# A change to a kernel

A Trainium2 kernel in Tile. Each change is traced through the code before it is run; then its result is given, and at the end why.

## The inputs

From the reference program:

~~~python
D_MODEL = 1024
BATCH = 1
SEQ = 512
DEPTH = 2
A_HEADS = 4
A_HEAD_DIM = 64
A_WIDTH = A_HEADS * 2 * A_HEAD_DIM
Q_BLOCK = 128
B_WIDTH = 512
B_GROUPS = 4
B_GROUP_DIM = B_WIDTH // B_GROUPS
B_CHUNK = 128
C_HEADS = 8
C_HEAD_DIM = 64
C_WIDTH = C_HEADS * C_HEAD_DIM
C_PATTERNS = ((128, 1), (512, 4), (2048, 16))
C_BLOCK = 128
N_BRANCH = 3
BRANCH_WIDTH = 512
IN_COLS = 4 * A_WIDTH + 3 * B_WIDTH + 4 * C_WIDTH + N_BRANCH * D_MODEL
ROPE_THETA = 500000.0
ROPE_FRAC = 4
EPS = 1e-6
kernel_name = 'hybrid_diffattn_sgu_dilated_gated_merge'
_drawn_inputs = setup_inputs
def setup_inputs(seed: int = 0) -> dict:
    key = jax.random.key(seed)
    ks = jax.random.split(key, 16)
    f32 = jnp.float32
    x = jax.random.normal(ks[0], (BATCH, SEQ, D_MODEL), f32)
    positions = jnp.broadcast_to(jnp.arange(SEQ, dtype=jnp.int32)[None, :], (BATCH, SEQ))
    norm_g = 1.0 + 0.05 * jax.random.normal(ks[1], (DEPTH, D_MODEL), f32)
    w_in = jax.random.normal(ks[2], (DEPTH, D_MODEL, IN_COLS), f32) * D_MODEL ** -0.5
    lam_q1 = 0.1 * jax.random.normal(ks[3], (DEPTH, A_HEAD_DIM), f32)
    lam_k1 = 0.1 * jax.random.normal(ks[4], (DEPTH, A_HEAD_DIM), f32)
    lam_q2 = 0.1 * jax.random.normal(ks[5], (DEPTH, A_HEAD_DIM), f32)
    lam_k2 = 0.1 * jax.random.normal(ks[6], (DEPTH, A_HEAD_DIM), f32)
    subln_g = 1.0 + 0.05 * jax.random.normal(ks[7], (DEPTH, 2 * A_HEAD_DIM), f32)
    sgu_ln_g = 1.0 + 0.05 * jax.random.normal(ks[8], (DEPTH, B_WIDTH), f32)
    sgu_ln_b = 0.02 * jax.random.normal(ks[9], (DEPTH, B_WIDTH), f32)
    sgu_w = jax.random.normal(ks[10], (DEPTH, B_GROUPS, B_CHUNK, B_CHUNK), f32) * B_CHUNK ** -0.5
    sgu_b = 1.0 + 0.1 * jax.random.normal(ks[11], (DEPTH, B_GROUPS, B_CHUNK), f32)
    w_branch = jax.random.normal(ks[12], (DEPTH, N_BRANCH, BRANCH_WIDTH, D_MODEL), f32) * BRANCH_WIDTH ** -0.5
    w_out = jax.random.normal(ks[13], (DEPTH, D_MODEL, D_MODEL), f32) * (2.0 * D_MODEL) ** -0.5
    final_g = 1.0 + 0.05 * jax.random.normal(ks[14], (D_MODEL,), f32)
    return {'x': x, 'positions': positions, 'norm_g': norm_g, 'w_in': w_in,
            'lam_q1': lam_q1, 'lam_k1': lam_k1, 'lam_q2': lam_q2, 'lam_k2': lam_k2,
            'subln_g': subln_g, 'sgu_ln_g': sgu_ln_g, 'sgu_ln_b': sgu_ln_b,
            'sgu_w': sgu_w, 'sgu_b': sgu_b, 'w_branch': w_branch, 'w_out': w_out,
            'final_g': final_g}
def setup_inputs(seed=0):
    import zlib
    import numpy as np
    out = dict(_drawn_inputs(seed))
    spreads = {}
    factors = {'lam_q1': 2.984,
     'lam_k1': 3.338,
     'lam_q2': 3.522,
     'subln_g': 4.694,
     'sgu_ln_g': 8.0,
     'sgu_ln_b': 28.677,
     'sgu_b': 2.706}
    for name, (base, spread) in spreads.items():
        noise = np.random.default_rng([zlib.crc32(name.encode()), seed]).standard_normal(out[name].shape)
        drawn = base * np.exp(spread * noise) if base else spread * noise
        out[name] = __import__('jax').numpy.asarray(drawn.astype(out[name].dtype))
    for name, factor in factors.items():
        out[name] = (out[name] * factor).astype(out[name].dtype)
    return out
~~~

## The kernel

This version passes the check below.

~~~python
import math
from functools import partial
from contextlib import ExitStack, contextmanager
import concourse.bass as bass
import concourse.tile as tile
from concourse import mybir
from concourse._compat import with_exitstack
from concourse.masks import make_identity
F32 = mybir.dt.float32
F32R = mybir.dt.float32r
BF16 = mybir.dt.bfloat16
I32 = mybir.dt.int32
AF = mybir.ActivationFunctionType
ALU = mybir.AluOpType
AX = mybir.AxisListType
PSUM = bass.MemoryType.PSUM
P = 128
D = 1024
S = 512
DEPTH = 2
KC = D // P
EPS = 1e-6
BIG = 3.0e38
GELU_C = math.sqrt(2.0 / math.pi)
C_AQ, C_AK, C_AV, C_AZ = 0, 512, 1024, 1536
C_U, C_VB, C_BZ = 2048, 2560, 3072
C_CQ, C_CK, C_CV, C_CZ = 3584, 4096, 4608, 5120
C_GL = 5632
BR_A, BR_B, BR_C = 0, 1, 2
RAWB = 2
PRIO = 300
LOMOD = 5
FIRST_G = 32
FILLS = 25
STEPS = ((0, 1), (2,), (3,))
PAIRS = (("q", 0, "k", 0), ("z", 0, "q", 1), ("k", 1, "z", 1), ("q", 2, "k", 2), ("z", 2, "q", 3), ("k", 3, "z", 3))
NEEDS = ((0,), (1, 2), (3,), (4, 5))
NEEDS_Z = (1, 2, 4, 5)
EIGHT = {("pp", br, i) for br in (BR_A, BR_C) for i in range(6) if (br, i) != (BR_C, 5)}
EIGHT |= {("bz2", 0), ("bz2", 2), ("gl2", BR_B, 0)}
def plan():
    start = [("vb",), ("val", BR_A), ("val", BR_C), ("mix",), ("pp", BR_A, 0)]
    a = [("pp", BR_A, 1), ("pp", BR_A, 2), ("u2", 0)] + [("pp", BR_A, i) for i in range(3, 6)] + [("vbn",), ("u2", 2), ("bz2", 0), ("pp", BR_C, 0)]
    c = [("pp", BR_C, i) for i in range(1, 6)] + [("bz2", 2)]
    gl = [("gl2", n, d) for d in (0, 2, 4, 6) for n in (BR_B, BR_A, BR_C)]
    pb = [("pb", n, d) for d in (0, 2, 4, 6) for n in (BR_B, BR_A, BR_C)]
    end = gl[:1] + [("after", "C"), ("sgu",)] + gl[1:2]
    for i in range(12):
        end += [pb[i], ("pb", pb[i][1], pb[i][2] + 1)] + gl[i + 2 : i + 3]
    return start + a + [("after", "A")] + c + end + [("out",)]
COLS = {BR_A: (C_AQ, C_AK, C_AV, C_AZ), BR_C: (C_CQ, C_CK, C_CV, C_CZ)}
def pair_units(it, a, b):
    return [("T", a), ("T", b)] if it in EIGHT else [("S", a, b)]
def item_units(it):
    kind = it[0]
    if kind in ("vb", "val"):
        c = C_VB if kind == "vb" else C_AV if it[1] == BR_A else C_CV
        return [("M", c, k) for k in range(4)]
    if kind in ("u2", "bz2"):
        c = C_U if kind == "u2" else C_BZ
        return pair_units(it, c + it[1] * P, c + it[1] * P + P)
    if kind == "pp":
        cols = dict(zip("qkvz", COLS[it[1]]))
        a, i, b, j = PAIRS[it[2]]
        c = cols[a] + i * P, cols[b] + j * P
        return pair_units(it, *c)
    if kind == "gl2":
        c = C_GL + it[1] * D + it[2] * P
        return pair_units(it, c, c + P)
    if kind == "pb":
        return [("B", it[1], it[2] // 2)] if it[2] % 2 == 0 else []
    if kind == "out":
        return [("O", e) for e in range(8)]
    return []
GROUPS = [u for it in plan() for u in item_units(it)]
UNITS = [u for g in GROUPS for u in ([("T", g[1]), ("T", g[2])] if g[0] == "S" else [g])]
NU = len(UNITS)
NSLOT = 6
@with_exitstack
def hybrid_kernel(ctx: ExitStack, tc, xT, posr, wpack, tabs, cvec, pvec, rvec, lamv, sguw, outT):
    nc = tc.nc
    V, A, G, T = nc.vector, nc.scalar, nc.gpsimd, nc.tensor
    SE = (G, V, G, G)
    def pool(name, bufs=1, **kw):
        return ctx.enter_context(tc.tile_pool(name=name, bufs=bufs, **kw))
    const = pool("const")
    wp = pool("wp")
    per = pool("per")
    att = pool("att")
    tmp = pool("tmp")
    sm = pool("sm", bufs=4)
    dr = pool("dr", space=bass.MemoryType.DRAM)
    pj_p = pool("pj", bufs=2, space=PSUM)
    s_p = pool("s", bufs=2, space=PSUM)
    to_p = pool("to", bufs=4, space=PSUM)
    def t2k(tag, bufs=2, dt=F32, name=None):
        return tmp.tile([P, S], dt, tag=tag, bufs=bufs, name=name or tag)
    def t4k(tag, bufs, dt=F32, name=None):
        return att.tile([P, 2, S], dt, tag=tag, bufs=bufs, name=name or tag)
    def ps_pj():
        return pj_p.tile([P, S], F32, tag="pj", name="ps_pj")
    def ps_s():
        return s_p.tile([P, S], F32, tag="s", name="ps_s")
    def ps_to():
        return to_p.tile([P, S], F32, tag="to", name="ps_to")
    raws, slots = {}, []
    newest = [None, None]
    @contextmanager
    def behind_weights():
        with tc.issue_after(newest[0]), tc.issue_after(newest[1]):
            yield
    made, used, loaded, split_up = [0], [0], [0], [0]
    def load():
        while loaded[0] < min(split_up[0] + RAWB, NU * DEPTH):
            raws[loaded[0]] = raw = wp.tile([P, 1024], F32, tag="raw", bufs=RAWB, name="raw")
            nc.sync.dma_start(out=raw, in_=wpack[loaded[0]])
            loaded[0] += 1
    def load_half(u, i):
        if i == 0:
            raws[u] = wp.tile([P, 1024], F32, tag="raw", bufs=RAWB, name="raw")
            loaded[0] += 1
        nc.sync.dma_start(out=raws[u][:, i * S : i * S + S], in_=wpack[u, :, i * S : i * S + S])
    def slot(src, dst=None):
        if dst is None:
            made[0] += 1
            hi = wp.tile([P, S], F32R, tag="whi", bufs=NSLOT, name="whi")
            lo = wp.tile([P, S], F32R, tag="wlo", bufs=NSLOT - 1, name="wlo")
        else:
            hi, lo = dst
        on_g = made[0] % LOMOD == 0 and made[0] > FIRST_G
        with tc.high_priority(offset=PRIO):
            newest[0] = A.activation(out=hi, in_=src, func=AF.Copy).ins
            r = (G if on_g else V).tensor_tensor(out=lo, in0=src, in1=hi.bitcast(F32), op=ALU.subtract)
            if not on_g:
                newest[1] = r.ins
        slots.append((hi, lo))
    def weights():
        for l in range(DEPTH):
            for g in GROUPS:
                u = split_up[0]
                load()
                if g[0] == "S":
                    r1, r2 = raws.pop(u), raws.pop(u + 1)
                    a11, a12, a21, a22 = r1[:, :S], r1[:, S:], r2[:, :S], r2[:, S:]
                    t12, t34 = t4k("pr", 2, name="t12"), t4k("pr", 2, name="t34")
                    s1, s2, s3, s4 = t12[:, 0, :], t12[:, 1, :], t34[:, 0, :], t34[:, 1, :]
                    slot(a11)
                    yield
                    slot(a12)
                    yield
                    slot(a22)
                    with tc.high_priority(offset=PRIO):
                        SE[0].tensor_tensor(out=s1, in0=a21, in1=a22, op=ALU.add)
                        SE[1].tensor_tensor(out=s2, in0=s1, in1=a11, op=ALU.subtract)
                        SE[2].tensor_tensor(out=s3, in0=a11, in1=a21, op=ALU.subtract)
                        SE[3].tensor_tensor(out=s4, in0=a12, in1=s2, op=ALU.subtract)
                    split_up[0] += 2
                    load()
                    yield
                    for src in (s2, s3, s1, s4):
                        slot(src)
                        yield
                    continue
                raw = raws.pop(u)
                for i in range(2):
                    dst = None
                    if g[0] == "O" and g[1] >= KC // 2 and l == DEPTH - 1:
                        k = 2 * g[1] + i - KC
                        dst = xh[:, k, :], xl[:, k, :]
                    slot(raw[:, i * S : i * S + S], dst)
                    if i == 1:
                        split_up[0] += 1
                        load()
                    yield
    wgen = weights()
    def ahead(n=NSLOT):
        while made[0] - used[0] < n:
            if next(wgen, 0) == 0:
                return
    def take(n):
        while len(slots) < n:
            next(wgen)
        out = slots[:n]
        del slots[:n]
        return out
    def spent(n):
        used[0] += n
        ahead()
    one = const.tile([P, 1], F32, name="one")
    V.memset(one, 1.0)
    A.activation(out=one, in_=one, func=AF.Copy)
    pv = const.tile([P, 42], F32, name="pv")
    nc.scalar.dma_start(out=pv, in_=pvec)
    ng = pv[:, 0:16].rearrange("p (l k) -> p l k", l=DEPTH)
    fg = pv[:, 16:24]
    ln = pv[:, 26:42].rearrange("p (l i g) -> p l i g", l=DEPTH, i=2)
    cv = const.tile([P, 12], F32, name="cv")
    posi = const.tile([P, 32], I32, name="posi")
    tab = const.tile([P, 2, S], F32, name="tab")
    xh = per.tile([P, KC, S], F32R, name="xh")
    xl = per.tile([P, KC, S], F32R, name="xl")
    mh = per.tile([P, 4, 4, 256], F32R, name="mh")
    ml = per.tile([P, 4, 4, 256], F32R, name="ml")
    class X:
        def __init__(self, first=False):
            self.first = first
            self.h = att.tile([P, KC, S], F32R, tag="vs", name="xuh")
            self.l = []
            self.f = []
            self.ss = t2k("ob", name="ssum")
        def raw(self, kc):
            if kc % 2 == 0:
                self.f.append(t4k(("pth", "ptl")[kc // 4], 3, name="xf"))
            return self.f[kc // 2][:, kc % 2, :]
        def take(self, kc, l):
            xf = self.f[kc // 2][:, kc % 2, :]
            if kc % 2 == 0:
                self.l.append(t4k(("kh", "q")[kc // 4], 2, F32R, name="xul"))
            xl_ = self.l[kc // 2][:, kc % 2, :]
            A.activation(out=self.h[:, kc, :], in_=xf, func=AF.Copy, scale=ng[:, l, kc : kc + 1])
            V.scalar_tensor_tensor(
                out=xl_, in0=xf, scalar=ng[:, l, kc : kc + 1], in1=self.h[:, kc, :].bitcast(F32), op0=ALU.mult,
                op1=ALU.subtract,
            )
            self.square(kc)
        def square(self, kc, c=slice(0, S), part=False):
            xf = self.f[kc // 2][:, kc % 2, c]
            if kc == 0:
                A.activation(out=self.ss[:, c], in_=xf, func=AF.Square)
            else:
                sq = t2k("t1", name="sq")
                A.activation(out=sq[:, c], in_=xf, func=AF.Square)
                if part and kc == KC - 1:
                    self.sq = sq
                    return
                (V if kc == KC - 1 or self.first or c.start else G).tensor_tensor(out=self.ss[:, c], in0=self.ss[:, c], in1=sq[:, c], op=ALU.add)
        def pair(self, kc):
            return self.h[:, kc, :], self.l[kc // 2][:, kc % 2, :]
    x0 = X(True)
    for kc in range(KC):
        nc.sync.dma_start(out=x0.raw(kc), in_=xT[kc])
        if kc < 4:
            load_half(kc // 2, kc % 2)
    ident = const.tile([P, P], F32, name="ident")
    make_identity(nc, ident)
    ones = const.tile([P, P], F32, name="ones")
    V.memset(ones, 1.0)
    mhalf = const.tile([P, 4], F32, name="mhalf")
    V.memset(mhalf, -0.5)
    cosr = const.tile([P, S], F32, name="cosr")
    sinr = const.tile([P, S], F32, name="sinr")
    neglam = const.tile([P, DEPTH], F32, name="neglam")
    sg = const.tile([P, DEPTH], F32, name="sg")
    def tables():
        nc.scalar.dma_start(out=cv, in_=cvec)
        nc.scalar.dma_start(out=posi, in_=posr)
        G.memset(cosr, 1.0)
        G.memset(sinr, 0.0)
        r32 = t2k("ob", name="r32")
        hl = sm.tile([P, 2, 32], F32R, tag="r32", bufs=1, name="r32r")
        t, k = (t2k("sh", name="turn")[:, :320] for _ in range(2))
        ang, turns, kk, sn, nsn, cs, m = (r32[:, 32 * i : 32 * i + 32] for i in range(7))
        M0, M1 = 1.5 * 2.0**23, 1.5 * 2.0**35
        V.tensor_copy(out=ang, in_=posi)
        V.tensor_scalar(out=ang, in0=ang, scalar1=cv[:, 0:1], scalar2=None, op0=ALU.mult)
        V.tensor_copy(out=hl[:, 0, :], in_=ang)
        V.tensor_tensor(out=hl[:, 1, :], in0=ang, in1=hl[:, 0, :].bitcast(F32), op=ALU.subtract)
        def frac(t, k, mg):
            G.tensor_scalar(out=k, in0=t, scalar1=mg, scalar2=mg, op0=ALU.add, op1=ALU.subtract)
            G.tensor_tensor(out=t, in0=t, in1=k, op=ALU.subtract)
        G.tensor_tensor(
            out=t.rearrange("p (a j c) -> p a j c", a=2, j=5),
            in0=hl.bitcast(F32).unsqueeze(2).to_broadcast([P, 2, 5, 32]),
            in1=cv[:, 2:12].rearrange("p (a j) -> p a j", a=2).unsqueeze(3).to_broadcast([P, 2, 5, 32]), op=ALU.mult,
        )
        frac(t, k, M1)
        frac(t, k, M0)
        V.tensor_reduce(out=turns, in_=t.rearrange("p (i c) -> p c i", i=10), axis=AX.X, op=ALU.add)
        frac(turns, kk, M0)
        A.activation(out=sn, in_=turns, func=AF.Sin, scale=2.0 * math.pi)
        G.tensor_scalar(out=nsn, in0=sn, scalar1=-1.0, scalar2=None, op0=ALU.mult)
        V.scalar_tensor_tensor(out=m, in0=turns, scalar=-1.0, in1=turns, op0=ALU.mult, op1=ALU.max)
        A.activation(out=cs, in_=m, func=AF.Sin, scale=-2.0 * math.pi, bias=cv[:, 1:2])
        trig = dr.tile([3, 8, S], F32, name="trig")
        for i, t in enumerate((cs, nsn, sn)):
            nc.sync.dma_start(out=trig[i].rearrange("f (g j) -> (f g) j", j=32), in_=t)
        for b in (0, 64):
            for r in (0, 8):
                nc.sync.dma_start(out=cosr[b + r : b + r + 8, :], in_=trig[0])
                nc.sync.dma_start(out=sinr[b + r : b + r + 8, :], in_=trig[1 + r // 8])
    def lambdas():
        nc.sync.dma_start(out=tab, in_=tabs)
        lam_in = t2k("z", 5, name="lam_in")
        nc.sync.dma_start(out=lam_in, in_=lamv.partition_broadcast(P))
        l4 = lam_in.rearrange("p (l q t d) -> p l q t d", l=DEPTH, q=2, t=2)
        lp = t2k("z", 5, name="lp")
        lpv = lp[:, : DEPTH * 2 * 64].rearrange("p (l q d) -> p l q d", l=DEPTH, q=2)
        le = const.tile([P, DEPTH * 2], F32, name="le")
        lam_init = [0.8 - 0.6 * math.exp(-0.3 * l) for l in range(DEPTH)]
        for l in range(DEPTH):
            V.tensor_tensor(out=lpv[:, l], in0=l4[:, l, :, 0, :], in1=l4[:, l, :, 1, :], op=ALU.mult)
            V.tensor_reduce(out=le[:, 2 * l : 2 * l + 2], in_=lpv[:, l], axis=AX.X, op=ALU.add)
        A.activation(out=le, in_=le, func=AF.Exp)
        for l in range(DEPTH):
            nl = neglam[:, l : l + 1]
            V.tensor_tensor(out=nl, in0=le[:, 2 * l + 1 : 2 * l + 2], in1=le[:, 2 * l : 2 * l + 1], op=ALU.subtract)
            V.tensor_scalar(out=nl, in0=nl, scalar1=-lam_init[l], scalar2=None, op0=ALU.add)
            V.tensor_scalar(
                out=sg[:, l : l + 1], in0=pv[:, 24 + l : 25 + l], scalar1=0.5 * (1.0 - lam_init[l]), scalar2=None,
                op0=ALU.mult,
            )
    tables()
    for kc in range(KC):
        x0.take(kc, 0)
        if kc % 2 == 1:
            ahead(min(NSLOT, kc + 1))
    ahead()
    def rms_sum(sqs):
        n = sqs[0].shape[-1] // P
        ps = ps_s()
        for b in range(n):
            for i, sq in enumerate(sqs):
                T.matmul(
                    ps[:, b : b + 1], lhsT=sq[:, b * P : (b + 1) * P], rhs=ones[:, 0:1], start=i == 0,
                    stop=i == len(sqs) - 1,
                )
        ro = sm.tile([P, 4], F32, tag="ro", name="ro")[:, :n]
        V.tensor_scalar(out=ro, in0=ps[:, :n], scalar1=1.0 / D, scalar2=EPS, op0=ALU.mult, op1=ALU.add)
        rp = sm.tile([P, 4], F32, tag="rp", bufs=2, name="rp")[:, :n]
        G.tensor_tensor(out=rp, in0=ro, in1=mhalf[:, :n], op=ALU.pow)
        return rp
    def rms_spread(rp):
        n = rp.shape[-1]
        dg = t2k("ob", name="dg")[:, : n * P]
        V.tensor_tensor(
            out=dg.rearrange("p (b j) -> p b j", b=n), in0=ident.unsqueeze(1).to_broadcast([P, n, P]),
            in1=rp.unsqueeze(2).to_broadcast([P, n, P]), op=ALU.mult,
        )
        bc = ps_s()[:, : n * P]
        T.matmul(bc, lhsT=ones, rhs=dg, start=True, stop=True)
        return bc
    def mm3(ps, wh, wl, mh, ml, first, last):
        T.matmul(ps, lhsT=wh, rhs=mh, start=first, stop=False)
        T.matmul(ps, lhsT=wh, rhs=ml, start=False, stop=False)
        T.matmul(ps, lhsT=wl, rhs=mh, start=False, stop=last)
    def split(dst_h, dst_l, src, e=V):
        A.activation(out=dst_h, in_=src, func=AF.Copy)
        e.tensor_tensor(out=dst_l, in0=src, in1=dst_h.bitcast(F32), op=ALU.subtract)
    def proj_T(ps, src):
        for i, (wh, wl) in enumerate(take(2)):
            wh, wl = (w.rearrange("p (k c) -> p k c", k=4) for w in (wh, wl))
            for k in range(4):
                kc = 4 * i + k
                mm3(ps, wh[:, k, :], wl[:, k, :], *src(kc), kc == 0, kc == KC - 1)
                if k == 3:
                    spent(1)
                yield 0.65
    def proj_M(banks, src, at):
        for k2 in range(4):
            for i, (wh, wl) in enumerate(take(2)):
                kc = 2 * k2 + i
                mh_, ml_ = src(kc)
                for tb in range(4):
                    ts = slice(tb * P, (tb + 1) * P)
                    T.matmul(banks[tb], lhsT=mh_[:, ts], rhs=wh, start=kc == 0, stop=False)
                    T.matmul(banks[tb], lhsT=ml_[:, ts], rhs=wh, start=False, stop=False)
                    T.matmul(banks[tb], lhsT=mh_[:, ts], rhs=wl, start=False, stop=kc == KC - 1)
                    if tb == 3:
                        spent(1)
                    yield 0.65
                if kc in at:
                    at[kc]()
    def xs(kc):
        return xh[:, kc, :], xl[:, kc, :]
    swap = list(range(8, 16)) + list(range(0, 8)) + list(range(16, 32))
    def rope(z, out):
        sh = t2k("ob", name="rsh")
        V.stream_shuffle(out=sh, in_=z, mask=swap)
        V.tensor_tensor(out=out, in0=z, in1=cosr, op=ALU.mult)
        G.tensor_tensor(out=sh, in0=sh, in1=sinr, op=ALU.mult)
        G.tensor_tensor(out=out, in0=out, in1=sh, op=ALU.add)
        return out
    def silu2(ps, z=None):
        if z is None:
            z = t2k("z", 5)
        th = t2k("z", 5, name="th")
        A.activation(out=th, in_=ps, func=AF.Tanh, scale=0.5)
        V.scalar_tensor_tensor(out=z, in0=th, scalar=1.0, in1=ps, op0=ALU.add, op1=ALU.mult)
        return z
    def gelu2(z, out):
        n = z.shape[-1]
        w = t2k("t1", name="gw")[:, :n]
        th = t2k("z", 5, name="gth")[:, :n]
        A.activation(out=w, in_=z, func=AF.Square)
        V.scalar_tensor_tensor(out=w, in0=w, scalar=1.0 / 0.044715, in1=z, op0=ALU.add, op1=ALU.mult)
        A.activation(out=th, in_=w, func=AF.Tanh, scale=0.044715 * GELU_C)
        V.scalar_tensor_tensor(out=out, in0=th, scalar=1.0, in1=z, op0=ALU.add, op1=ALU.mult)
    HALF = (slice(0, 64), slice(64, 128))
    LT, RT = slice(0, 256), slice(256, 512)
    def mixes(blocks):
        for h in range(2):
            b11, b12, b21, b22 = blocks(h)
            def t2(tag, bufs=2):
                return t2k(tag, bufs, name="tm").rearrange("p (k c) -> p k c", k=2)
            m1, m2, m3, m4 = t2("t1"), t2("ob"), t2("sh"), t2("z", 5)
            V.tensor_tensor(out=m1, in0=b12, in1=b11, op=ALU.subtract)
            G.tensor_tensor(out=m3, in0=b22, in1=b12, op=ALU.subtract)
            V.tensor_tensor(out=m2, in0=b22, in1=m1, op=ALU.subtract)
            G.tensor_tensor(out=m4, in0=b21, in1=m2, op=ALU.subtract)
            for i, m in enumerate((m1, m2, m3, m4)):
                split(mh[:, i, 2 * h : 2 * h + 2, :], ml[:, i, 2 * h : 2 * h + 2, :], m)
    def seven(bank=ps_to):
        def prod(src):
            ((wh, wl),) = take(1)
            wh, wl = (w.rearrange("p (k c) -> p k c", k=4) for w in (wh, wl))
            ps = bank()[:, :256]
            for k in range(4):
                mm3(ps, wh[:, k, :], wl[:, k, :], *src(k), k == 0, k == 3)
                if k == 3:
                    spent(1)
                yield 0.325
            return ps
        def quarter(i, c):
            return lambda k: (xh[:, 4 * i + k, c], xl[:, 4 * i + k, c])
        def mixed(i):
            return lambda k: (mh[:, i, k, :], ml[:, i, k, :])
        z1, z2 = (t2k("z", 5, name="zs") for _ in range(2))
        ea, eb = t2k("sh", name="ea"), t2k("t1", name="eb")
        e1, e2, e3, e4 = ea[:, LT], ea[:, RT], eb[:, LT], eb[:, RT]
        def add(out, ps, o, e=V):
            e.tensor_tensor(out=out, in0=ps, in1=o, op=ALU.add)
        p = yield from prod(quarter(0, LT))
        A.activation(out=e1, in_=p, func=AF.Copy)
        p = yield from prod(quarter(1, LT))
        add(z1[:, LT], p, e1)
        p = yield from prod(mixed(3))
        A.activation(out=z2[:, LT], in_=p, func=AF.Copy)
        p = yield from prod(mixed(1))
        add(e2, p, e1)
        p = yield from prod(mixed(2))
        add(e3, p, e2)
        add(z2[:, LT], z2[:, LT], e3, G)
        p = yield from prod(mixed(0))
        add(e4, p, e2)
        add(z2[:, RT], p, e3)
        p = yield from prod(quarter(1, RT))
        add(z1[:, RT], p, e4)
        return z1, z2
    def layer(l, xu, parts):
        last = l == DEPTH - 1
        done = set()
        qk = {}
        val = {}
        mg = []
        yhl = {}
        ny = {}
        sgu, norm = {}, {}
        def new_y(name="yf"):
            return att.tile([P, 4, S], F32, tag="yf", bufs=3, name=name)
        def i_vb():
            sgu["vb"] = vb = new_y("vb")
            sgu["uz"] = [t4k(t, 3, name="uz") for t in ("pth", "ptl")]
            st = sm.tile([P, 4, 6], F32, tag="st", bufs=1, name="st")
            def norm_sum():
                norm["rst"] = rms_sum([xu.ss])
            def spread():
                bc = rms_spread(norm["rst"])
                norm["rbc"] = rbc = t2k("sh", name="rbc")
                A.activation(out=rbc, in_=bc, func=AF.Copy)
            banks = [ps_to() for _ in range(4)]
            yield from proj_M(banks, xu.pair, {1: norm_sum, 4: spread})
            mv = sm.tile([P, 4, 2], F32, tag="mv", bufs=1, name="mv")
            rv = sm.tile([P, 4, 1], F32, tag="rv", bufs=1, name="rv")
            sgu["norm"] = st, mv, rv
            for tb in range(4):
                A.activation(out=vb[:, tb, :], in_=banks[tb], func=AF.Copy, scale=norm["rst"][:, tb : tb + 1])
        def prepare(kc):
            xsc = xu.f[kc // 2][:, kc % 2, :]
            st, mv, rv = sgu["norm"]
            tb = kc // 2
            o = sgu["vb"][:, tb, :]
            with behind_weights():
                V.scalar_tensor_tensor(
                    out=xsc, in0=xsc, scalar=ng[:, l, kc : kc + 1], in1=norm["rbc"], op0=ALU.mult, op1=ALU.mult
                )
                if kc % 2:
                    gelu2(o, o)
                    V.bn_stats(out=st[:, tb, :], in_=o)
                    V.bn_aggr(out=mv[:, tb, :], in_=st[:, tb : tb + 1, :])
                if kc == KC - 1:
                    V.tensor_scalar(out=rv, in0=mv[:, :, 1:2], scalar1=4.0 * EPS, scalar2=None, op0=ALU.add)
                    G.tensor_tensor(out=rv[:, :, 0], in0=rv[:, :, 0], in1=mhalf, op=ALU.pow)
        def split_x(kc):
            with behind_weights():
                split(xh[:, kc, :], xl[:, kc, :], xu.f[kc // 2][:, kc % 2, :])
                if l == 0 and kc == KC - 1:
                    lambdas()
        def i_mix():
            def blocks(h):
                a, b = xu.f[h], xu.f[2 + h]
                return a[:, :, LT], a[:, :, RT], b[:, :, LT], b[:, :, RT]
            with behind_weights():
                mixes(blocks)
            return
            yield
        def pair(it, use, bank=ps_pj):
            if it not in EIGHT:
                z = yield from seven(bank)
            for i in range(2):
                if it in EIGHT:
                    ps = ps_pj()
                    yield from proj_T(ps, xs)
                    use(i, ps, False)
                else:
                    use(i, z[i], True)
        def i_after(name):
            while name not in done:
                yield 1e6
        def i_u2(g):
            yield from pair(("u2", g), lambda i, z, own: gelu2(z, sgu["uz"][g // 2][:, i, :]))
        def i_vbn():
            vb = sgu["vb"]
            _, mv, rv = sgu["norm"]
            nb = sm.tile([P, 4], F32, tag="nb", bufs=1, name="nb")
            V.scalar_tensor_tensor(out=nb, in0=mv[:, :, 0], scalar=-1.0, in1=rv[:, :, 0], op0=ALU.mult, op1=ALU.mult)
            for tb in range(4):
                A.activation(
                    out=vb[:, tb, :], in_=vb[:, tb, :], func=AF.Identity, scale=rv[:, tb, :], bias=nb[:, tb : tb + 1]
                )
            return
            yield
        def i_bz2(g):
            def use(i, z, own):
                uz = sgu["uz"][g // 2][:, i, :]
                G.tensor_tensor(out=uz, in0=uz, in1=silu2(z, z if own else None), op=ALU.mult)
            yield from pair(("bz2", g), use)
        def i_sgu():
            vb, uz = sgu["vb"], sgu["uz"]
            sgw = [att.tile([P, S], F32, tag="kl", bufs=2, name="sgw") for _ in range(2)]
            nc.scalar.dma_start(out=sgw[0], in_=rvec[l : l + 1, :].partition_broadcast(P))
            nc.scalar.dma_start(out=sgw[1], in_=sguw[l])
            t = att.tile([P, 2, 4, S], F32R, tag="vs", name="yB")
            yhl[BR_B] = [[t[:, 0, 0:2], t[:, 0, 2:4]], [t[:, 1, 0:2], t[:, 1, 2:4]]]
            wc = sgw[1].rearrange("p (g t) -> p g t", g=4)
            G.affine_select(
                out=wc, in_=wc, pattern=[[0, 4], [1, P]], base=0, channel_multiplier=-1, compare_op=ALU.is_ge,
                fill=0.0,
            )
            pw = ps_s()
            T.matmul(pw, lhsT=ones, rhs=sgw[1], start=True, stop=True)
            add = t2k("t1", name="add")
            for g in range(4):
                gs = slice(g * P, (g + 1) * P)
                V.scalar_tensor_tensor(
                    out=add[:, gs], in0=pw[:, gs], scalar=ln[:, l, 1, g : g + 1], in1=sgw[0][:, gs], op0=ALU.mult,
                    op1=ALU.add,
                )
            yield 0.9
            for g in range(4):
                pm = ps_s()
                for tb in range(4):
                    T.matmul(
                        pm[:, tb * P : (tb + 1) * P], lhsT=vb[:, tb, g * P : (g + 1) * P],
                        rhs=wc[:, g, :], start=True, stop=True,
                    )
                ob = t2k("ob")
                V.scalar_tensor_tensor(
                    out=ob.rearrange("p (n t) -> p n t", n=4), in0=pm.rearrange("p (n t) -> p n t", n=4),
                    scalar=ln[:, l, 0, g : g + 1],
                    in1=add[:, g * P : (g + 1) * P].unsqueeze(1).to_broadcast([P, 4, P]), op0=ALU.mult, op1=ALU.add,
                )
                V.scalar_tensor_tensor(
                    out=ob, in0=ob, scalar=0.25, in1=uz[g // 2][:, g % 2, :], op0=ALU.mult, op1=ALU.mult
                )
                split(yhl[BR_B][0][g // 2][:, g % 2, :], yhl[BR_B][1][g // 2][:, g % 2, :], ob)
                yield 0.9
        def i_val(br):
            if br == BR_A:
                val[br] = v = new_y("va")
                banks = [ps_pj(), ps_pj(), ps_s(), ps_s()]
                yield from proj_M(banks, xu.pair, {kc: partial(prepare, kc) for kc in range(KC)})
                for tb in range(4):
                    A.activation(
                        out=v[:, tb, :], in_=banks[tb], func=AF.Copy, scale=norm["rst"][:, tb : tb + 1]
                    )
                return
            banks = [ps_to() for _ in range(4)]
            yield from proj_M(banks, xu.pair, {kc: partial(split_x, kc) for kc in range(KC)})
            val[br] = v = att.tile([P, 4, 8, P], F32R, tag="vs", name="vs")
            for tb in range(4):
                p8 = banks[tb].rearrange("p (h e) -> p h e", h=8)
                r, o = norm["rst"][:, tb : tb + 1], v[:, tb]
                A.activation(out=o[:, :, 0:64], in_=p8, func=AF.Copy, scale=r)
                V.scalar_tensor_tensor(
                    out=o[:, :, 64:128], in0=p8, scalar=r, in1=o[:, :, 0:64].bitcast(F32), op0=ALU.mult,
                    op1=ALU.subtract,
                )
        def i_pp(br, i):
            def use(n, ps, own):
                kind, h = PAIRS[i][2 * n : 2 * n + 2]
                if kind == "z":
                    qk[br, h, "z"] = silu2(ps, ps if own else None)
                    return
                t1 = rope(ps, ps if own else t2k("z", 5, name="t1"))
                hl = qk[br, h, kind] = t4k("q" if kind == "q" else "kh", 2, F32R, name=kind)
                split(hl[:, 0, :], hl[:, 1, :], t1)
            yield from pair(("pp", br, i), use, ps_to if (br, i) == (BR_A, 0) else ps_pj)
        gth, acc = {}, {}
        def i_gl2(n, d):
            def use(i, z, own):
                th = z if own else t2k("z", 5, name="gth")
                A.activation(out=th, in_=z, func=AF.Tanh, scale=0.5)
                gth[n, d + i] = th
            yield from pair(("gl2", n, d), use, ps_pj if (n, d) in ((BR_B, 0), (BR_A, 0)) else ps_to)
        def take_y(n):
            tags = ("kh", "q") if n == BR_A else ("pth", "ptl")
            hl = [[t4k(t, 2 if n == BR_A else 3, F32R, name="y") for _ in range(2)] for t in tags]
            yhl[n] = hl
            for h in range(4):
                split(hl[0][h // 2][:, h % 2, :], hl[1][h // 2][:, h % 2, :], ny[n][:, h, :])
        wbs = {}
        def i_pb(n, d):
            if d == 0 and n != BR_B:
                take_y(n)
            if d % 2 == 0:
                wbs[0] = take(2)
            wh, wl = (w.rearrange("p (k c) -> p k c", k=4) for w in wbs[0][d % 2])
            pb = ps_pj()
            yh, yl = yhl[n]
            for kc in range(4):
                k = kc // 2, kc % 2
                mm3(pb, wh[:, kc, :], wl[:, kc, :], yh[k[0]][:, k[1], :], yl[k[0]][:, k[1], :], kc == 0, kc == 3)
                if kc == 3:
                    spent(1)
                yield 0.65
            th = gth.pop((n, d))
            if n == BR_B:
                acc[d] = t2k("ob", name="acc")
                V.scalar_tensor_tensor(out=acc[d], in0=th, scalar=1.0, in1=pb, op0=ALU.add, op1=ALU.mult)
                return
            V.scalar_tensor_tensor(out=th, in0=th, scalar=1.0, in1=pb, op0=ALU.add, op1=ALU.mult)
            G.tensor_tensor(out=acc[d], in0=acc[d], in1=th, op=ALU.add)
            if n == BR_C:
                if d % 2 == 0:
                    if d < 6:
                        t = att.tile([P, 2, 2, S], F32R, tag="yf", bufs=3, name="mg")
                        mg.append((t[:, 0], t[:, 1]))
                    else:
                        mg.append((t4k("pth", 3, F32R, name="mgh"), t4k("ptl", 3, F32R, name="mgl")))
                split(mg[-1][0][:, d % 2, :], mg[-1][1][:, d % 2, :], acc.pop(d))
        xn = [None]
        def merged(kc):
            return mg[kc // 2][0][:, kc % 2, :], mg[kc // 2][1][:, kc % 2, :]
        def i_out():
            xn[0] = x_ = X()
            held = {}
            todo = [(e, slice(0, S)) for e in range(KC // 2 if last else KC)]
            if last:
                todo += [(e, c) for c in (LT, RT) for e in range(KC // 2, KC)]
            for e, c in todo:
                xr = t2k("sh", name="xr")[:, c]
                nc.scalar.dma_start(out=xr, in_=(xT[e, :, c] if l == 0 else x1d[e, :, c]))
                ps = ps_to()[:, c]
                if not last or e < KC // 2:
                    yield from proj_T(ps, merged)
                else:
                    if c is LT:
                        held[e] = take(2)
                    for i, (wh, wl) in enumerate(held[e]):
                        wh, wl = (w.rearrange("p (k c) -> p k c", k=4) for w in (wh, wl))
                        for k in range(4):
                            kc = 4 * i + k
                            mh, ml = merged(kc)
                            mm3(ps, wh[:, k, :], wl[:, k, :], mh[:, c], ml[:, c], kc == 0, kc == KC - 1)
                            yield 0.325
                xf = (x_.raw(e) if c.start == 0 else x_.f[e // 2][:, e % 2, :])[:, c]
                V.scalar_tensor_tensor(out=xf, in0=ps, scalar=0.5, in1=xr, op0=ALU.mult, op1=ALU.add)
                if last:
                    x_.square(e, c, True)
                else:
                    x_.take(e, l + 1)
                    nc.sync.dma_start(out=x1d[e], in_=xf)
                if c is RT and e == KC // 2:
                    final(LT)
            if last:
                final(RT)
        def final(c):
            x_ = xn[0]
            bc = rms_spread(rms_sum([x_.ss[:, c], x_.sq[:, c]]))
            for e in range(KC):
                xf = x_.f[e // 2][:, e % 2, c]
                V.scalar_tensor_tensor(out=xf, in0=xf, scalar=fg[:, e : e + 1], in1=bc, op0=ALU.mult, op1=ALU.mult)
                (nc.sync, nc.scalar)[e % 2].dma_start(out=outT[e, :, c], in_=xf)
        fns = {
            "vb": i_vb, "mix": i_mix, "vbn": i_vbn, "after": i_after, "u2": i_u2, "bz2": i_bz2, "sgu": i_sgu, "val": i_val, "pp": i_pp, "gl2": i_gl2, "pb": i_pb, "out": i_out,
        }
        def dense(items):
            for it in items:
                yield from fns[it[0]](*it[1:])
                done.add(it)
        late, ons = [], []
        def scores(br, h, step, r0=None):
            q, k = qk[br, h, "q"], qk[br, h, "k"]
            pss = [ps_s() for _ in range(2)]
            at, w0 = {}, 0
            for i in step:
                at[i] = slice(w0, w0 + (i + 1) * P)
                w0 = at[i].stop
            for i in step:
                qs = slice(i * P, (i + 1) * P)
                W = (i + 1) * P
                for t, (a, b) in enumerate(((0, 0), (0, 1), (1, 0))):
                    for m in range(2):
                        T.matmul(
                            pss[m][:, at[i]], lhsT=q[HALF[m], a, qs], rhs=k[HALF[m], b, :W], start=t == 0, stop=t == 2
                        )
            pr = t4k("pr", 2)
            rds = {}
            for i in step:
                W = (i + 1) * P
                nm = sm.tile([P, 2], F32, tag="nm", name="nm")
                den = sm.tile([P, 2], F32, tag="den", name="den")
                for m in range(2):
                    o = pr[:, m, at[i]]
                    V.tensor_tensor_reduce(
                        out=o, in0=pss[m][:, at[i]], in1=tab[:, 0 if br == BR_A else 1, S - W :], op0=ALU.add,
                        op1=ALU.min, scale=-0.125, scalar=BIG, accum_out=nm[:, m : m + 1],
                    )
                    A.activation(
                        out=o, in_=o, func=AF.Exp, scale=-1.0, bias=nm[:, m : m + 1], accum_out=den[:, m : m + 1],
                    )
                rds[i] = rd = sm.tile([P, 2], F32, tag="rd", name="rd") if r0 is None else r0[:, i, :]
                V.reciprocal(out=rd, in_=den)
                if br == BR_A:
                    c = sm.tile([P, 1], F32, tag="c", name="c")
                    V.tensor_scalar(
                        out=c, in0=den[:, 0:1], scalar1=rd[:, 1:2], scalar2=neglam[:, l : l + 1], op0=ALU.mult,
                        op1=ALU.mult,
                    )
                    V.scalar_tensor_tensor(
                        out=pr[:, 0, at[i]], in0=pr[:, 1, at[i]], scalar=c, in1=pr[:, 0, at[i]], op0=ALU.mult,
                        op1=ALU.add,
                    )
                else:
                    for m in range(2):
                        o = pr[:, m, at[i]]
                        A.activation(out=o, in_=o, func=AF.Copy, scale=rd[:, m : m + 1])
            return {i: (pr[:, :, at[i]], rds[i]) for i in step}
        def transposed(pr, m, i):
            pt = ps_to().rearrange("p (j q) -> p j q", j=4)
            for j in range(i + 1):
                T.transpose(pt[:, j, :], pr[:, m, j * P : (j + 1) * P], ident)
            return pt[:, : i + 1, :]
        def attention_a(fill):
            v = val[BR_A]
            yf = new_y()
            ny[BR_A] = yf
            prev = None
            for n in range(13):
                cur = None
                if n < 12:
                    h, step = n // 3, STEPS[n % 3]
                    need(*(("pp", BR_A, i_) for i_ in NEEDS[h]))
                    if n % 3 == 0:
                        po = ps_to().rearrange("p (i e) -> p i e", i=4)
                        r0 = sm.tile([P, 4, 2], F32, tag="r0", bufs=2, name="r0")
                        so = sm.tile([P, 4], F32, tag="so", bufs=2, name="so")
                    cur = (h, scores(BR_A, h, step, r0), po, r0, so)
                    fill()
                if prev is not None:
                    h, prs, po_, r0_, so_ = prev
                    pTs = {}
                    for i, (pr, rd) in prs.items():
                        pt = transposed(pr, 0, i)
                        pTs[i] = pT = att.tile([P, 4, P], F32, tag="pth", bufs=3, name="pT")
                        A.activation(out=pT[:, : i + 1, :], in_=pt, func=AF.Copy)
                    if late and 0 not in prs:
                        late.pop(0)()
                    fill()
                    for i, pT in pTs.items():
                        for j in range(i + 1):
                            T.matmul(
                                po_[:, i, :], lhsT=pT[:, j, :], rhs=v[:, j, h * P : (h + 1) * P], start=j == 0,
                                stop=j == i,
                            )
                        junk = tmp.tile([P, P], BF16, tag="junk", bufs=1, name="junk")
                        A.activation(
                            out=junk, in_=po_[:, i, :], func=AF.Square, scale=r0_[:, i, 0:1],
                            accum_out=so_[:, i : i + 1],
                        )
                    if 3 in prs:
                        G.tensor_scalar(out=so_, in0=so_, scalar1=1.0 / P, scalar2=EPS, op0=ALU.mult, op1=ALU.add)
                        G.tensor_tensor(out=so_, in0=so_, in1=mhalf, op=ALU.pow)
                        G.tensor_tensor(out=so_, in0=so_, in1=r0_[:, :, 0], op=ALU.mult)
                        def scaled(po_=po_, r0_=so_):
                            on = t2k("ob", name="on").rearrange("p (i e) -> p i e", i=4)
                            V.tensor_tensor(
                                out=on, in0=po_, in1=r0_.unsqueeze(2).to_broadcast([P, 4, P]), op=ALU.mult
                            )
                            return on
                        def finish(h=h):
                            on = ons.pop()
                            need(("pp", BR_A, NEEDS_Z[h]))
                            pt = ps_to()
                            for b in range(4):
                                T.transpose(pt[:, b * P : (b + 1) * P], on[:, b, :], ident)
                            V.scalar_tensor_tensor(
                                out=yf[:, h, :], in0=pt, scalar=sg[:, l : l + 1], in1=qk[BR_A, h, "z"], op0=ALU.mult,
                                op1=ALU.mult,
                            )
                        late.extend((lambda: ons.append(scaled()), finish))
                prev = cur
            fill()
        def attention_c(fill):
            yf = new_y()
            ny[BR_C] = yf
            prev = None
            for n in range(13):
                cur = None
                if n < 12:
                    h, step = n // 3, STEPS[n % 3]
                    need(*(("pp", BR_C, i_) for i_ in NEEDS[h]))
                    if n % 3 == 0:
                        po = [ps_to() for _ in range(2)]
                    if n % 3 < 2:
                        pts = []
                        for m in range(2):
                            ph = att.tile([P, 4, 256], F32R, tag="pth", bufs=3, name="pth")
                            pl = att.tile([P, 4, 256], F32R, tag="ptl", bufs=3, name="ptl")
                            for t in (ph, pl):
                                G.memset(t[:, step[0] + 1, 0:P].bitcast(F32), 0.0)
                            pts.append((ph, pl))
                    cur = (h, scores(BR_C, h, step), po, pts)
                    fill()
                if late:
                    late.pop(0)()
                if prev is not None:
                    h, prs, po_, pts_ = prev
                    for m in range(2):
                        for i, (pr, _) in prs.items():
                            pt = transposed(pr, m, i)
                            o = slice((i % 2) * P, (i % 2 + 1) * P)
                            split(pts_[m][0][:, : i + 1, o], pts_[m][1][:, : i + 1, o], pt)
                        fill(0.5)
                    i = max(prs)
                    if i % 2:
                        need(("val", BR_C))
                        v = val[BR_C]
                        c = slice((i - 1) * P, (i + 1) * P)
                        for m in range(2):
                            for j in range(i + 1):
                                for s_, pt in enumerate(pts_[m]):
                                    T.matmul(
                                        po_[m][:, c], lhsT=v[:, j, 2 * h + m, :], rhs=pt[:, j, :],
                                        start=j + s_ == 0, stop=j == i and s_ == 1,
                                    )
                    if i == 3:
                        need(("pp", BR_C, NEEDS_Z[h]))
                        ob = t2k("ob")
                        for m in range(2):
                            A.activation(out=ob[HALF[m]], in_=po_[m][64:128], func=AF.Copy)
                            V.tensor_tensor(out=ob[HALF[m]], in0=po_[m][0:64], in1=ob[HALF[m]], op=ALU.add)
                        V.scalar_tensor_tensor(
                            out=yf[:, h, :], in0=ob, scalar=0.5, in1=qk[BR_C, h, "z"], op0=ALU.mult, op1=ALU.mult
                        )
                prev = cur
        stream = dense(parts)
        debt = [0.0]
        def pull():
            return next(stream, None)
        def need(*its):
            for it in its:
                while it not in done:
                    debt[0] -= pull()
        def run(fn, budget, name):
            debt[0] = 0.0
            def fill(w=1.0):
                debt[0] += budget / FILLS * w
                while debt[0] > 0:
                    debt[0] -= pull()
            fn(fill)
            done.add(name)
        def cost(first, after):
            flat = {"vbn": 0.0}
            items = parts[parts.index(first) + 1 : parts.index(after)]
            return sum(flat.get(it[0], 10.4 if it in EIGHT else 9.1) for it in items)
        need(("pp", BR_A, 0))
        run(attention_a, cost(("pp", BR_A, 0), ("after", "A")), "A")
        run(attention_c, cost(("after", "A"), ("after", "C")), "C")
        while pull() is not None:
            pass
        return xn[0]
    x1d = dr.tile([KC, P, S], F32, name="x1d")
    x = x0
    for l in range(DEPTH):
        x = layer(l, x, plan())
def _tables():
    import numpy as np
    q = np.arange(P)[:, None] + (S - P)
    k = np.arange(S)[None, :]
    delta = q - k
    causal = np.where(delta >= 0, 0.0, -BIG)
    count = (delta <= 128).astype(int) + (delta % 4 == 0) + (delta % 16 == 0)
    count = np.where(delta >= 0, count, 0)
    logc = np.where(count > 0, 8.0 * np.log(np.maximum(count, 1)), -BIG)
    tabs = np.stack([causal, logc], axis=1).astype(np.float32)
    cvec = np.zeros((P, 12), np.float32)
    rest = 0.15915494309189533576888376337251436203445964574
    for j in range(5):
        e = math.floor(math.log2(abs(rest)))
        q = math.floor(rest * 2.0 ** (11 - e)) * 2.0 ** (e - 11)
        cvec[:, 2 + j] = cvec[:, 7 + j] = q
        rest -= q
    cvec[:, 0] = np.repeat(500000.0 ** (-np.arange(8) * 2.0 / 16.0), 16).astype(np.float32)
    cvec[:, 1] = np.float32(math.pi / 2.0)
    return np.ascontiguousarray(tabs), cvec
def _pack(i):
    import numpy as np
    i = {k: np.asarray(v) for k, v in i.items()}
    w = np.empty((DEPTH * NU, P, 1024), np.float32)
    for l in range(DEPTH):
        wi = i["w_in"][l].reshape(KC, P, -1)
        wb = i["w_branch"][l].reshape(3, 4, P, 4, 2, P)
        wo = i["w_out"][l].reshape(KC, P, KC, P)
        for n, u in enumerate(UNITS):
            if u[0] == "T":
                a = wi[:, :, u[1] : u[1] + P].transpose(1, 0, 2)
            elif u[0] == "M":
                a = wi[2 * u[2] : 2 * u[2] + 2, :, u[1] : u[1] + 512].transpose(1, 0, 2)
            elif u[0] == "B":
                a = wb[u[1], :, :, u[2]].transpose(1, 2, 0, 3)
            else:
                a = wo[:, :, u[1]].transpose(1, 0, 2)
            w[l * NU + n] = a.reshape(P, 1024)
    tabs, cvec = _tables()
    pvec = np.concatenate(
        [
            i["norm_g"].reshape(DEPTH * KC, P).T,
            i["final_g"].reshape(KC, P).T,
            i["subln_g"].T,
            np.stack([i["sgu_ln_g"], i["sgu_ln_b"]], axis=1).reshape(DEPTH * 2 * 4, P).T,
        ],
        axis=1,
    )
    rvec = i["sgu_b"].reshape(DEPTH, S)
    lamv = np.stack([i["lam_q1"], i["lam_k1"], i["lam_q2"], i["lam_k2"]], axis=1).reshape(1, -1)
    sguw = i["sgu_w"].transpose(0, 3, 1, 2).reshape(DEPTH, P, S)
    c = np.ascontiguousarray
    return {
        "in_xT": c(i["x"].reshape(S, D).T).reshape(KC, P, S),
        "in_posr": c(np.tile(i["positions"].reshape(16, 32), (8, 1))),
        "in_wpack": w,
        "in_tabs": tabs,
        "in_cvec": cvec,
        "in_pvec": c(pvec),
        "in_rvec": c(rvec),
        "in_lamv": c(lamv),
        "in_sguw": c(sguw),
    }
def kernel(**inputs):
    import numpy as _np
    import concourse.bacc as _bacc
    import concourse.tile as _tile
    from concourse.bass_utils import run_bass_kernel_spmd as _run
    nc = _bacc.Bacc("TRN2", target_bir_lowering=False, num_devices=1, dynamic_dma_scratch_size=1024)
    arrays = _pack(inputs)
    args = [
        nc.dram_tensor(name, a.shape, mybir.dt.from_np(a.dtype), kind="ExternalInput").ap()
        for name, a in arrays.items()
    ]
    args.append(nc.dram_tensor("out_0", (KC, P, S), F32, kind="ExternalOutput").ap())
    with _tile.TileContext(nc, schedule_with_timeline_sim=True) as tc:
        hybrid_kernel(tc, *args)
    r = _run(nc, [arrays], core_ids=[0])
    got = _np.asarray(r.results[0]["out_0"]).reshape(D, S)
    return _np.ascontiguousarray(got.T).reshape(1, S, D)
~~~

## The check

Each version is built for the chip and then run in the instruction-level simulator with its race detector on. The run must end, and the outputs must be finite and agree with the reference within bounds. A version can fail by a data race, a semaphore race, a deadlock, NaN or inf, wrong values, a read of memory that it has not written, or a refusal by the build. The simulator fills memory that was never written with NaN and refuses most reads of bytes that still belong to an earlier tile. Tile gives a tile its slot at its first write; tiles of one tag take their slots in the order in which the code first writes them, while other ready work may be reordered; a deadlock over slots is found when the kernel is built.

## Change 1, to the kernel above

~~~diff
--- before.py
+++ after.py
@@ -14,6 +14,7 @@
 ALU = mybir.AluOpType
 AX = mybir.AxisListType
 PSUM = bass.MemoryType.PSUM
+ORDER = mybir.DependencyInfo(mybir.DependencyClass.NoSync, mybir.DependencyReason.DATA)
 P = 128
 D = 1024
 S = 512
@@ -76,6 +77,16 @@
 UNITS = [u for g in GROUPS for u in ([("T", g[1]), ("T", g[2])] if g[0] == "S" else [g])]
 NU = len(UNITS)
 NSLOT = 6
+class Behind:
+    def __init__(self, tc, eng, newest, n):
+        self.tc, self.eng, self.newest, self.n = tc, eng, newest, n
+    def __getattr__(self, name):
+        fn = getattr(self.eng, name)
+        def issue(*a, **k):
+            r = fn(*a, **k)
+            self.tc.add_manual_dep(r.ins, self.newest[self.n].name, ORDER, reason="behind the weights")
+            return r
+        return issue
 @with_exitstack
 def hybrid_kernel(ctx: ExitStack, tc, xT, posr, wpack, tabs, cvec, pvec, rvec, lamv, sguw, outT):
     nc = tc.nc
@@ -120,19 +131,21 @@
             raws[u] = wp.tile([P, 1024], F32, tag="raw", bufs=RAWB, name="raw")
             loaded[0] += 1
         nc.sync.dma_start(out=raws[u][:, i * S : i * S + S], in_=wpack[u, :, i * S : i * S + S])
-    def slot(src, dst=None):
+    def slot(src, dst=None, plain=True):
         if dst is None:
             made[0] += 1
             hi = wp.tile([P, S], F32R, tag="whi", bufs=NSLOT, name="whi")
-            lo = wp.tile([P, S], F32R, tag="wlo", bufs=NSLOT - 1, name="wlo")
+            lo = wp.tile([P, S], F32R, tag="wlo", bufs=NSLOT, name="wlo")
         else:
             hi, lo = dst
         on_g = made[0] % LOMOD == 0 and made[0] > FIRST_G
         with tc.high_priority(offset=PRIO):
-            newest[0] = A.activation(out=hi, in_=src, func=AF.Copy).ins
-            r = (G if on_g else V).tensor_tensor(out=lo, in0=src, in1=hi.bitcast(F32), op=ALU.subtract)
-            if not on_g:
-                newest[1] = r.ins
+            a = nc.scalar.activation(out=hi, in_=src, func=AF.Copy).ins
+            r = (G if on_g else nc.vector).tensor_tensor(out=lo, in0=src, in1=hi.bitcast(F32), op=ALU.subtract)
+            if plain and dst is None:
+                newest[0] = a
+                if not on_g:
+                    newest[1] = r.ins
         slots.append((hi, lo))
     def weights():
         for l in range(DEPTH):
@@ -158,7 +171,7 @@
                     load()
                     yield
                     for src in (s2, s3, s1, s4):
-                        slot(src)
+                        slot(src, plain=False)
                         yield
                     continue
                 raw = raws.pop(u)
@@ -890,6 +903,7 @@
         while pull() is not None:
             pass
         return xn[0]
+    V, A = Behind(tc, nc.vector, newest, 1), Behind(tc, nc.scalar, newest, 0)
     x1d = dr.tile([KC, P, S], F32, name="x1d")
     x = x0
     for l in range(DEPTH):
~~~

### Trace

1. The diff, hunk by hunk.
 - `ORDER` is a NoSync dependency record.
 - `Behind` wraps an engine: each call also runs `add_manual_dep(r.ins, newest[n].name, ...)`.
 - `slot()` raises tag `wlo` from 5 to 6 bufs, issues through `nc.scalar` and `nc.vector`, and updates `newest` only if `plain and dst is None`.
 - The slots of s2, s3, s1, s4 pass `plain=False`.
 - Just before `x1d`, `V, A` become wrappers, so layer code is ordered behind the newest plain weight split.

2. Names. `V` and `A` are closure cells, so `rope`, `silu2`, `X.take` and `seven` see the wrappers once `layer` runs. `SE` and the default `e=V` of `split` were bound earlier and keep the plain engine; they only miss an edge. `ahead()` runs before the rebinding, so `newest[0]` and `newest[1]` are set. Index 1 holds only VectorE instructions (`if not on_g`) and index 0 only ScalarE ones, so every edge stays on one in-order queue. The edge removes no semaphore. `issue_after` places its edge from the traced instruction to the earlier one, the same orientation as `r.ins` to `newest`. `slot` itself avoids the wrapper.

3. Space: `wlo` grows by 2048 bytes. Per partition:
 - wp: 8192 + 12288 + 12288 = 32768
 - per: 4 * 16384 = 65536
 - att: vs 16384, pth and ptl 24576, kh and q 16384, pr 8192, yf 24576, kl 4096 = 94208
 - tmp: 12288 + 10240 + 256 = 22784
 - const about 9760, sm about 1280

 The total is 226336. Active memory is 229376; less the 1024 of `dynamic_dma_scratch_size` it is 228352. About 2016 bytes remain. That is narrow, but it fits.

4. Can a plain split wait for something traced later? Then gated work would wait behind it in a cycle. `ahead` keeps `made - used` at most 6. The seventh hi takes the slot of a weight whose last matmul precedes `spent(1)`. With 5 `wlo` slots, the sixth lo would have waited for matmuls not yet traced, and gated evacuations would then sit behind it. Six bufs close this: lo and hi now both wait only on traced matmuls. In `proj_M`, `spent` follows `tb == 3`; in `seven` and `i_pb` it follows the last `mm3`.

5. Does `plain=False` hide the wait but leave it through tag order? A plain hi after s4's hi cannot be written before s4's, and s4 lives in t34, a `pr` tile that may wait for transposes traced later. The timing must be counted. Attention A costs 52 + 18.2 + 10.4 + 10.4 = 91, so 3.64 per fill.
 - u2 0: its a22 is the 11th slot after pp A0, traced when 5 are used (cost 13, fill 4: n=2, after scores 2). t12 then waits for pr 1 and t34 for pr 2. The next plain split comes at 10 used, cost 23.4, fill 7, the second fill of n=3. The transposes of pr 2 are traced just before that fill.
 - u2 2: a22 at cost 53.3, fill 15 (n=7, second). t34 waits for pr 7, transposed in n=8. The next plain is at 63.7, fill 18 (n=9). The readers are traced.

6. Attention C: 41.6 + 9.1 + 10.4 + 10.4 = 71.5, so 2.86 per unit of fill. pp C5 is the S group. Its a22 is at 33.8, about 11.8, in n=6 after scores 6; t34 waits for pr 6, transposed in n=7. The next plain is at 44.2, about 15.45, in n=8. It is clear again. For gl2 A0, a22 is traced near the end, after pr 11. The next plain needs 2 of its own products used, which lie beyond `("after", "C")`, when every transpose is traced. The remaining gl2 groups share `pr` only among themselves.

7. New cycle through `z` (5 bufs)? A seven-product evacuation that waits for a z slot blocks its bank, its matmuls, the whi release and thus `newest`. Long-lived z tiles are read in `finish`, which is traced later. At u2 0, heads 0 and 1 hold two; z1, z2 and one gth make five. At u2 2, fill 18, heads 1, 2 and 3 hold three; z1 and z2 make five. The sixth, gth, is written after cost 70.2, fill 20, while `finish` of head 1 is traced in n=9 before fill 19. That is tight, but closed. In C, z of head 1 is consumed at n=6, before C5's evacuations. In the merge phase at most four gth tiles live at once.

8. `q` and `kh` (2 bufs): q of head h+2 needs the scores of head h. A4 begins at 40.3, in n=6, when the scores of head 1 (n 3 to 5) are traced; C4 begins near n=6 likewise. pj banks are evacuated by `rope` into z, so they do not hang on these. `pr` tiles of scores wait for slot(s1) or slot(s4) traced later (pr 8, pr 9), but no plain split waits for those tiles.

9. Layer change and end. The last-layer O splits that write `xh` and `xl` pass `dst`, so `dst is None` keeps them out of `newest`; their earlier readers, the gl2 products, are traced. Layer 1's vb splits wait on O matmuls traced before them, and `x_.take` behind them adds no edge backwards. `raw` reloads wait for the S sums, hence for the same `pr` releases as step 5.

10. Races and values: arithmetic is unchanged and data edges remain. G-side lo splits are absent from `newest`, which loses only ordering preference.

11. Weighing. The riskiest places are plain splits behind S groups under tag order, and the z count of exactly five. `bufs=NSLOT` on wlo, the `plain` condition and the fill counts close them. What stays open is whether the scheduler sees a dependency missed by hand, or a small space reserve not printed. The forecast is a pass; a deadlock at build would be the likeliest failure.

Verdict before the run: it passes the check (chance of passing: 77 in 100).

### Result

The version passed the check. It also gave the right result on a Trainium2 chip.

## Why change 1 passed

A near version deadlocked:

~~~text
DeadlockException: Deadlock detected!
Tile raw_6120 (needed by I-6121, InstDMACopy from kernel.py::127) is waiting for a slot of tag 'raw' (without tag= or offset=, a tile's tag is its name) of pool 'wp' (bufs=2); all of that tag's slots are held by raw_6030, raw_6074.
Tile wlo_6117 (needed by I-6119, InstTensorTensor from kernel.py::144) is waiting for a slot of tag 'wlo' (without tag= or offset=, a tile's tag is its name) of pool 'wp' (bufs=5); all of that tag's slots are held by wlo_6011, wlo_6027, wlo_6055, wlo_6071, wlo_6101.
[cut]
~~~

From that version to this one:

~~~diff
--- before.py
+++ after.py
@@ -136,5 +136,5 @@
             made[0] += 1
             hi = wp.tile([P, S], F32R, tag="whi", bufs=NSLOT, name="whi")
-            lo = wp.tile([P, S], F32R, tag="wlo", bufs=NSLOT - 1, name="wlo")
+            lo = wp.tile([P, S], F32R, tag="wlo", bufs=NSLOT, name="wlo")
         else:
             hi, lo = dst
~~~

The easiest place to break was the low half of the newest plain split. `ahead` allows `made[0] - used[0]` to reach 6, so when split n is traced, only splits up to n-6 are certain to be spent. With `bufs=NSLOT - 1`, the lo of n needs the slot of n-5, whose last matmul may not be traced yet. That lo becomes `newest[1]`. Every later `V` call in a layer gets an edge to it through `Behind`, PSUM evacuations included. Those evacuations free the banks that the matmuls reading n-5 need, which closes a cycle. With `bufs=NSLOT`, lo needs only n-6, as hi does.

The near version differs in that line alone. Its message shows `wlo_6117`, wanted by the `InstTensorTensor` I-6119, with all five slots held. `raw_6120` is stuck too, likely because the waiting split still reads a raw tile. The message does not print the gated evacuation, so that link is inferred from the code.

The first kernel also had five lo slots. There only instructions inside `behind_weights` (`prepare`, `split_x`, `mixes`, with `lambdas`) were gated, and ordinary evacuations could pass a waiting lo. The rule on slots comes from the code and the message.

The trace in hindsight. Step 4 decided it: it named the fifth-slot wait, the evacuations behind it and the sixth buffer that closes it, which the near run supports. Recounted: 226336 bytes used and 2016 left; cost 91 with 3.64 per fill, and 71.5 with 2.86; u2 0 at 13 and 23.4, u2 2 at 53.3 and 63.7, C5 at 33.8 and 44.2; `finish` of head 1 before fill 19, against gth at fill 20. The build settles the doubts of step 11 about an unprinted space reserve and a dependency missed by hand. The orientation of `add_manual_dep` in step 2 rested on the call's unseen behaviour; the pass fits it but does not isolate it.

To carry over. When instructions that evacuate PSUM are ordered behind the newest prefetched weight split, compare the prefetch depth with the bufs of every tag that split writes. Each slot it needs must be released by readers, best ones traced before it, that do not depend on the gated evacuations.
